# When the output matmuls of a head start relative to the state chain and the decode-token state update

A Trainium2 kernel in raw Bass, reviewed for correctness before it was run.

## The reference

~~~python
import math
import jax, jax.numpy as jnp
from jax import lax
import numpy as np
D_MODEL = 2048
BATCH = 1
SEQ = 512
DEPTH = 2
DEC_BATCH = 8
DEC_SEQ = 1
PAST_LEN = 4096
PAGE_SIZE = 128
HEAD_DIM = 128
H_HG = 4
H_ML = 6
H_RT = 6
W_HG = H_HG * HEAD_DIM
W_ML = H_ML * HEAD_DIM
W_RT = H_RT * HEAD_DIM
D_MIX = W_HG + W_ML + W_RT
CONV_W = 4
HG_CHUNK = 16
CHUNK = 64
ROPE_BASE = 10000.0
EPS = 1e-6
COL_SIZES = (W_HG, W_HG, W_HG,
             W_ML, W_ML, W_ML, H_ML, H_ML,
             W_RT, W_RT, W_RT,
             D_MIX)
N_IN = sum(COL_SIZES)
kernel_name = 'hymba_hgrn2_mlstm_retnet_step'
def _rmsnorm(x, g):
    xf = x.astype(jnp.float32)
    y = xf * lax.rsqrt(jnp.mean(xf * xf, axis=-1, keepdims=True) + EPS)
    return (y * g.astype(jnp.float32)).astype(x.dtype)
def _to_heads(x, n_heads):
    b, t, _ = x.shape
    return x.reshape(b, t, n_heads, -1).transpose(0, 2, 1, 3).astype(jnp.float32)
def _to_chunks(x, chunk):
    b, h, t = x.shape[:3]
    x = x.reshape((b, h, t // chunk, chunk) + x.shape[3:])
    return jnp.moveaxis(x, 2, 0)
def _from_chunks(x):
    n, b, h, c = x.shape[:4]
    return jnp.moveaxis(x, 0, 2).reshape((b, h, n * c) + x.shape[4:])
def _head_norm(o, gain, center):
    if center:
        o = o - jnp.mean(o, axis=-1, keepdims=True)
    o = o * lax.rsqrt(jnp.mean(o * o, axis=-1, keepdims=True) + EPS)
    b, h, t, d = o.shape
    return o.transpose(0, 2, 1, 3).reshape(b, t, h * d) * gain.astype(jnp.float32)
def _rope(x, pos):
    half = x.shape[-1] // 2
    inv_freq = ROPE_BASE ** (-jnp.arange(half, dtype=jnp.float32) / half)
    ang = pos[:, None] * inv_freq[None, :]
    cos, sin = jnp.cos(ang), jnp.sin(ang)
    x1, x2 = x[..., :half], x[..., half:]
    return jnp.concatenate([x1 * cos - x2 * sin, x1 * sin + x2 * cos], axis=-1)
def _hgrn2_chunked(q, k, v, log_f, s0):
    t = q.shape[2]
    chunk = math.gcd(t, HG_CHUNK)
    mask = jnp.tril(jnp.ones((chunk, chunk), dtype=bool))
    def body(s, inp):
        qc, kc, vc, gc = inp
        b = jnp.cumsum(gc, axis=2)
        inter = jnp.einsum('bhtk,bhkv->bhtv', qc * jnp.exp(b), s)
        diff = b[:, :, :, None, :] - b[:, :, None, :, :]
        decay = jnp.exp(jnp.where(mask[:, :, None], diff, -jnp.inf))
        a = jnp.einsum('bhtk,bhsk,bhtsk->bhts', qc, kc, decay)
        intra = jnp.einsum('bhts,bhsv->bhtv', a, vc)
        b_last = b[:, :, -1:, :]
        s_new = (jnp.exp(b_last[:, :, 0, :])[..., None] * s
                 + jnp.einsum('bhsk,bhsv->bhkv', kc * jnp.exp(b_last - b), vc))
        return s_new, inter + intra
    s_fin, o = lax.scan(body, s0.astype(jnp.float32),
                        (_to_chunks(q, chunk), _to_chunks(k, chunk),
                         _to_chunks(v, chunk), _to_chunks(log_f, chunk)))
    return _from_chunks(o), s_fin
def _mlstm_chunked(q, k, v, ig, lf, c0, n0, m0):
    t = q.shape[2]
    chunk = math.gcd(t, CHUNK)
    mask = jnp.tril(jnp.ones((chunk, chunk), dtype=bool))
    def body(carry, inp):
        c, n, m = carry
        qc, kc, vc, ic, fc = inp
        b = jnp.cumsum(fc, axis=-1)
        d = jnp.where(mask, b[..., :, None] - b[..., None, :] + ic[..., None, :], -jnp.inf)
        m_inter = b + m[..., None]
        m_t = jnp.maximum(m_inter, jnp.max(d, axis=-1))
        inter_w = jnp.exp(m_inter - m_t)
        sc = jnp.einsum('bhtk,bhsk->bhts', qc, kc) * jnp.exp(d - m_t[..., None])
        num = (inter_w[..., None] * jnp.einsum('bhvk,bhtk->bhtv', c, qc)
               + jnp.einsum('bhts,bhsv->bhtv', sc, vc))
        den = inter_w * jnp.einsum('bhk,bhtk->bht', n, qc) + jnp.sum(sc, axis=-1)
        h = num / jnp.maximum(jnp.abs(den), jnp.exp(-m_t))[..., None]
        b_last = b[..., -1]
        w_s = b_last[..., None] - b + ic
        m_new = jnp.maximum(b_last + m, jnp.max(w_s, axis=-1))
        decay_c = jnp.exp(b_last + m - m_new)
        w_s = jnp.exp(w_s - m_new[..., None])
        c_new = decay_c[..., None, None] * c + jnp.einsum('bhs,bhsv,bhsk->bhvk', w_s, vc, kc)
        n_new = decay_c[..., None] * n + jnp.einsum('bhs,bhsk->bhk', w_s, kc)
        return (c_new, n_new, m_new), h
    (c_f, n_f, m_f), o = lax.scan(
        body, (c0.astype(jnp.float32), n0.astype(jnp.float32), m0.astype(jnp.float32)),
        (_to_chunks(q, chunk), _to_chunks(k, chunk), _to_chunks(v, chunk),
         _to_chunks(ig, chunk), _to_chunks(lf, chunk)))
    return _from_chunks(o), c_f, n_f, m_f
def _retention_chunked(q, k, v, s0):
    t, n_heads = q.shape[2], q.shape[1]
    chunk = math.gcd(t, CHUNK)
    mask = jnp.tril(jnp.ones((chunk, chunk), dtype=bool))
    log_g = jnp.log1p(-(2.0 ** (-5.0 - jnp.arange(n_heads, dtype=jnp.float32))))
    j = jnp.arange(chunk, dtype=jnp.float32)
    inter_d = jnp.exp(log_g[:, None] * (j + 1.0))
    rel = jnp.where(mask, j[:, None] - j[None, :], 0.0)
    intra_d = jnp.where(mask, jnp.exp(log_g[:, None, None] * rel), 0.0)
    state_d = jnp.exp(log_g[:, None] * (chunk - 1.0 - j))
    chunk_d = jnp.exp(log_g * chunk)
    def body(s, inp):
        qc, kc, vc = inp
        inter = inter_d[None, :, :, None] * jnp.einsum('bhtk,bhkv->bhtv', qc, s)
        sc = jnp.einsum('bhtk,bhsk->bhts', qc, kc) * intra_d[None]
        intra = jnp.einsum('bhts,bhsv->bhtv', sc, vc)
        s_new = (chunk_d[None, :, None, None] * s
                 + jnp.einsum('bhsk,bhsv->bhkv', kc * state_d[None, :, :, None], vc))
        return s_new, inter + intra
    s_fin, o = lax.scan(body, s0.astype(jnp.float32),
                        (_to_chunks(q, chunk), _to_chunks(k, chunk), _to_chunks(v, chunk)))
    return _from_chunks(o), s_fin
def _layer(x, c, pos, state, lb, g_norm, w_ada, b_ada, w_in, conv_w, conv_b,
           b_i, b_f, skip, w_gn, w_out):
    hg_s, ml_c, ml_n, ml_m, ml_conv, rt_s = state
    t = x.shape[1]
    mod = jax.nn.silu(c) @ w_ada + b_ada
    shift, scale, gate = jnp.split(mod, 3, axis=-1)
    h = _rmsnorm(x, g_norm) * (1.0 + scale[:, None, :]) + shift[:, None, :]
    cols = jnp.split(h @ w_in, np.cumsum(COL_SIZES)[:-1].tolist(), axis=-1)
    hq, hf, hi, mq, mk, mv, mi, mf, rq, rk, rv, z = cols
    lb_h = lb.reshape(H_HG, 1, HEAD_DIM).astype(jnp.float32)
    a = _to_heads(hf, H_HG)
    log_f = jnp.logaddexp(jnp.log(lb_h), jnp.log1p(-lb_h) + jax.nn.log_sigmoid(a))
    k_hg = (1.0 - lb_h) * jax.nn.sigmoid(-a)
    o_hg, hg_s_new = _hgrn2_chunked(_to_heads(hq, H_HG) * HEAD_DIM ** -0.5, k_hg,
                                    _to_heads(hi, H_HG), log_f, hg_s)
    qk_raw = jnp.concatenate([mq, mk], axis=-1)
    xpad = jnp.concatenate([ml_conv.astype(qk_raw.dtype), qk_raw], axis=1)
    conv = conv_b + sum(xpad[:, j:j + t, :] * conv_w[j] for j in range(CONV_W))
    new_conv = xpad[:, t:, :]
    q_c, k_c = jnp.split(jax.nn.silu(conv), 2, axis=-1)
    ig = (mi + b_i).astype(jnp.float32).transpose(0, 2, 1)
    lf = jax.nn.log_sigmoid((mf + b_f).astype(jnp.float32)).transpose(0, 2, 1)
    o_ml, ml_c_new, ml_n_new, ml_m_new = _mlstm_chunked(
        _to_heads(q_c, H_ML), _to_heads(k_c, H_ML) * HEAD_DIM ** -0.5, _to_heads(mv, H_ML),
        ig, lf, ml_c, ml_n, ml_m)
    q_r = _rope(_to_heads(rq, H_RT), pos)
    k_r = _rope(_to_heads(rk, H_RT), pos) * HEAD_DIM ** -0.5
    o_rt, rt_s_new = _retention_chunked(q_r, k_r, _to_heads(rv, H_RT), rt_s)
    o = jnp.concatenate([
        _head_norm(o_hg, w_gn[:W_HG], False),
        _head_norm(o_ml, w_gn[W_HG:W_HG + W_ML], True) + skip * q_c.astype(jnp.float32),
        _head_norm(o_rt, w_gn[W_HG + W_ML:], True)], axis=-1)
    o = o.astype(x.dtype) * jax.nn.silu(z)
    y = x + gate[:, None, :] * (o @ w_out)
    return y, (hg_s_new, ml_c_new, ml_n_new, ml_m_new, new_conv, rt_s_new)
def setup_inputs(seed: int = 0) -> dict:
    key = jax.random.key(seed)
    ks = jax.random.split(key, 24)
    def nrm(k, shape, s):
        return s * jax.random.normal(k, shape, dtype=jnp.float32)
    return {
        'x_prompt': nrm(ks[0], (BATCH, SEQ, D_MODEL), 1.0),
        'x_sample': nrm(ks[1], (DEC_BATCH, DEC_SEQ, D_MODEL), 1.0),
        'state_hgrn': nrm(ks[2], (DEPTH, DEC_BATCH, H_HG, HEAD_DIM, HEAD_DIM), 0.5),
        'state_mlstm_C': nrm(ks[3], (DEPTH, DEC_BATCH, H_ML, HEAD_DIM, HEAD_DIM), 0.5),
        'state_mlstm_n': nrm(ks[4], (DEPTH, DEC_BATCH, H_ML, HEAD_DIM), 0.5),
        'state_mlstm_m': nrm(ks[5], (DEPTH, DEC_BATCH, H_ML), 1.0),
        'state_mlstm_conv': nrm(ks[6], (DEPTH, DEC_BATCH, CONV_W - 1, 2 * W_ML), 1.0),
        'state_ret': nrm(ks[7], (DEPTH, DEC_BATCH, H_RT, HEAD_DIM, HEAD_DIM), 0.5),
        'c_prompt': nrm(ks[8], (BATCH, D_MODEL), 1.0),
        'c_sample': nrm(ks[9], (DEC_BATCH, D_MODEL), 1.0),
        'g_norm': 1.0 + nrm(ks[10], (DEPTH, D_MODEL), 0.02),
        'w_ada': nrm(ks[11], (DEPTH, D_MODEL, 3 * D_MODEL), 0.5 * D_MODEL ** -0.5),
        'b_ada': nrm(ks[12], (DEPTH, 3 * D_MODEL), 0.02),
        'w_in': nrm(ks[13], (DEPTH, D_MODEL, N_IN), D_MODEL ** -0.5),
        'hgrn_lb': nrm(ks[14], (DEPTH, W_HG), 1.0),
        'mlstm_conv_w': nrm(ks[15], (DEPTH, CONV_W, 2 * W_ML), CONV_W ** -0.5),
        'mlstm_conv_b': nrm(ks[16], (DEPTH, 2 * W_ML), 0.02),
        'mlstm_b_i': nrm(ks[17], (DEPTH, H_ML), 0.1),
        'mlstm_b_f': jnp.linspace(3.0, 6.0, H_ML, dtype=jnp.float32)[None, :] + nrm(ks[18], (DEPTH, H_ML), 0.1),
        'mlstm_skip': 1.0 + nrm(ks[19], (DEPTH, W_ML), 0.02),
        'w_gn': 1.0 + nrm(ks[20], (DEPTH, D_MIX), 0.02),
        'w_out': nrm(ks[21], (DEPTH, D_MIX, D_MODEL), D_MIX ** -0.5),
        'g_final': 1.0 + nrm(ks[22], (D_MODEL,), 0.02),
    }
def reference(x_prompt, x_sample, state_hgrn, state_mlstm_C, state_mlstm_n, state_mlstm_m,
              state_mlstm_conv, state_ret, c_prompt, c_sample, g_norm, w_ada, b_ada, w_in,
              hgrn_lb, mlstm_conv_w, mlstm_conv_b, mlstm_b_i, mlstm_b_f, mlstm_skip, w_gn,
              w_out, g_final):
    f32 = jnp.float32
    lb_cum = jnp.cumsum(jax.nn.softmax(hgrn_lb.astype(f32), axis=0), axis=0)
    lb_all = lb_cum - lb_cum[0:1]
    b_p, t_p = x_prompt.shape[0], x_prompt.shape[1]
    t_s = x_sample.shape[1]
    pos_p = jnp.arange(t_p, dtype=f32)
    pos_s = PAST_LEN + jnp.arange(t_s, dtype=f32)
    init_p = (jnp.zeros((b_p, H_HG, HEAD_DIM, HEAD_DIM), f32),
              jnp.zeros((b_p, H_ML, HEAD_DIM, HEAD_DIM), f32),
              jnp.zeros((b_p, H_ML, HEAD_DIM), f32),
              jnp.zeros((b_p, H_ML), f32),
              jnp.zeros((b_p, CONV_W - 1, 2 * W_ML), x_prompt.dtype),
              jnp.zeros((b_p, H_RT, HEAD_DIM, HEAD_DIM), f32))
    yp, ys = x_prompt, x_sample
    new_p, new_s = [], []
    for l in range(DEPTH):
        lw = (g_norm[l], w_ada[l], b_ada[l], w_in[l], mlstm_conv_w[l], mlstm_conv_b[l],
              mlstm_b_i[l], mlstm_b_f[l], mlstm_skip[l], w_gn[l], w_out[l])
        yp, sp = _layer(yp, c_prompt, pos_p, init_p, lb_all[l], *lw)
        st_l = (state_hgrn[l], state_mlstm_C[l], state_mlstm_n[l], state_mlstm_m[l],
                state_mlstm_conv[l], state_ret[l])
        ys, ss = _layer(ys, c_sample, pos_s, st_l, lb_all[l], *lw)
        new_p.append(sp)
        new_s.append(ss)
    y_prompt = _rmsnorm(yp, g_final)
    y_sample = _rmsnorm(ys, g_final)
    hgrn_p = jnp.stack([s[0] for s in new_p])
    mlstm_C_p = jnp.stack([s[1] for s in new_p])
    mlstm_n_p = jnp.stack([s[2] for s in new_p])
    mlstm_m_p = jnp.stack([s[3] for s in new_p])
    mlstm_conv_p = jnp.stack([s[4] for s in new_p])
    ret_p = jnp.stack([s[5] for s in new_p])
    hgrn_s = jnp.stack([s[0] for s in new_s])
    mlstm_C_s = jnp.stack([s[1] for s in new_s])
    mlstm_n_s = jnp.stack([s[2] for s in new_s])
    mlstm_m_s = jnp.stack([s[3] for s in new_s])
    mlstm_conv_s = jnp.stack([s[4] for s in new_s])
    ret_s = jnp.stack([s[5] for s in new_s])
    return (y_prompt, y_sample, hgrn_p, mlstm_C_p, mlstm_n_p, mlstm_m_p, mlstm_conv_p, ret_p,
            hgrn_s, mlstm_C_s, mlstm_n_s, mlstm_m_s, mlstm_conv_s, ret_s)
_drawn_inputs = setup_inputs
def setup_inputs(seed=0):
    import zlib
    import numpy as np
    out = dict(_drawn_inputs(seed))
    spreads = {}
    factors = {'mlstm_skip': 8.0, 'w_gn': 8.0, 'g_final': 2.826}
    for name, (base, spread) in spreads.items():
        noise = np.random.default_rng([zlib.crc32(name.encode()), seed]).standard_normal(out[name].shape)
        drawn = base * np.exp(spread * noise) if base else spread * noise
        out[name] = __import__('jax').numpy.asarray(drawn.astype(out[name].dtype))
    for name, factor in factors.items():
        out[name] = (out[name] * factor).astype(out[name].dtype)
    return out
~~~

## The kernel before

This version passed the check below.

Parts that the change does not touch are left out, as marked.

~~~python
from contextlib import ExitStack
import numpy as np
import concourse.bass as bass
from concourse import mybir
F32 = mybir.dt.float32
F32R = mybir.dt.float32r
U8 = mybir.dt.uint8
ALU = mybir.AluOpType
ACT = mybir.ActivationFunctionType
P = 128
DEPTH, D, T, NS, HD = 2, 2048, 512, 8, 128
KB = D // P
TOK = T + NS
HALF = TOK // 2
QUART = TOK // 4
CH = 128
NC = T // CH
H_HG, H_ML, H_RT = 4, 6, 6
NH = H_HG + H_ML + H_RT
W_HG, W_ML, W_RT = H_HG * HD, H_ML * HD, H_RT * HD
COL_HG = (W_HG, 0, 2 * W_HG)
COL_ML = (3 * W_HG, 3 * W_HG + W_ML, 3 * W_HG + 2 * W_ML)
COL_GATES = 3 * W_HG + 3 * W_ML
COL_RT = tuple(COL_GATES + 2 * H_ML + j * W_RT for j in range(3))
COL_Z = COL_GATES + 2 * H_ML + 3 * W_RT
CONV_W = 4
PAD = CONV_W - 1
EPS = 1e-6
SCALE = HD ** -0.5
PAST = 4096
LEVELS = 7
ADA_N = 512
ADA_GROUPS = 2 * D // ADA_N
ADA_K = 2
ADA_PIECES = KB // ADA_K
ADA_SLOTS = 5
ADA_PAIRS = ADA_GROUPS * ADA_PIECES // 2
ADA_LATE = 2
FIRST_PIECES = 32
FIRST_BLOCKS = ((0, 4), (4, 4), (8, 4), (12, 4))
FIRST_K = 4
SESSIONS = (16, 12)
SESSION_K = 4
GATE_PIECES = KB // ADA_K
RAW = 4
LOW_CUT = 4
LOW_FIRST = 4
TILES = 4 * NH + KB
R_GN, R_SKIP, R_CW = 0, NH, NH + H_ML
R_CB = R_CW + CONV_W * 2 * H_ML
R_NORM = R_CB + 2 * H_ML
R_LB = R_NORM + KB
N_PRM = R_LB + DEPTH * H_HG
N_BIAS = 3 * KB + KB
C_ID, C_NEG = 0, 128
C_SUM = 256
C_ONE = C_SUM + 9
C_PAIR = C_ONE + 128
N_CST = C_PAIR + 2
HC_D, HC_IN, HC_ST, HC_CD, HC_G = 0, 128, 640, 641, 645
N_HC = 653
GR = 98
KINDS = ["rt"] + ["hg"] * H_HG + ["ml"] * H_ML + ["rt"] * (H_RT - 1)
FIRST_ML = KINDS.index("ml")
BASE = {"hg": 0, "ml": H_HG, "rt": H_HG + H_ML}
COUNT = {"hg": H_HG, "ml": H_ML, "rt": H_RT}
COLS = {"hg": COL_HG, "ml": COL_ML, "rt": COL_RT}
STORES = {"hg": 2, "ml": 6, "rt": 2}
# ... lines 69 to 105 left out
def program(nc, x_cols, c_cols_d, prm_d, w_tiles, wo_tiles, w_gates, ada_first, conv_cols, st_hg, st_c, st_n, st_m, st_conv, st_rt,
# ... lines 107 to 109 left out
    with ExitStack() as ctx:
        def sb(name, *shape, dt=F32):
            return ctx.enter_context(nc.sbuf_tensor(name, list(shape), dt))
        def sem(name):
            return ctx.enter_context(nc.semaphore(name))
        pj = ctx.enter_context(nc.psum_tensor("pj", [P, 4, 512], F32))
        mx = ctx.enter_context(nc.psum_tensor("mx", [P, 4, 512], F32))
        cst = sb("cst", P, N_CST)
        lmask = sb("lmask", P, LEVELS * 128, dt=U8)
        with nc.sbuf_tensor("rows", [P, 2 * KB * TOK], F32) as rows_t:
# ... lines 120 to 130 left out
        with nc.sbuf_tensor("whi_third", [P, LEVELS * T], F32R) as third_t:
# ... lines 132 to 141 left out
        with nc.sbuf_tensor("wlo_third", [P, KB * P], F32R) as wlo_third:
            pass
        ss2 = sb("ss", P, 2, NS, HD)
        apart = sb("apart", P, 3, 4 * 32)
        big = lev[:, 4:6, :].rearrange("p a b -> p (a b)")
# ... lines 147 to 151 left out
        with nc.sbuf_tensor("spare_piece", [P, D], F32) as spare_t:
# ... lines 153 to 185 left out
        y_kept = nc.dram_tensor("y_kept", [DEPTH, P, KB * TOK], F32, kind="Internal").ap()
        v_kept = nc.dram_tensor("v_kept", [HD, NS], F32, kind="Internal").ap()
        rows_kept = nc.dram_tensor("rows_kept", [DEPTH, 2 * H_ML, T], F32, kind="Internal").ap()
# ... lines 189 to 225 left out
        ps = {n: sem("p_" + n) for n in ("score", "tr", "u", "o", "back", "ostr")}
        vs = {n: sem("v_" + n) for n in ("qk", "a", "chain", "ss", "ho", "blk", "lev", "pred",
                                         "conv_q", "conv_k", "ls", "lsz", "r", "qd", "osc", "nrow", "kw", "d1", "var")}
        as_ = {n: sem("a_" + n) for n in ("vt", "kt", "sr", "apart", "l1", "kk", "cvk",
# ... lines 230 to 245 left out
        FIN = [(b, m) for b in (0, 1, 4, 2, 3) for m in range(4)]
        FIN_EARLY = 8
        FIN_BANKS = (mx[:, 0], mx[:, 1], pj[:, 0], pj[:, 1], mx[:, 2], pj[:, 2], pj[:, 3])
# ... lines 249 to 259 left out
        def scorec(l, h, x):
            per = [LEVELS + 1 if k == "hg" else 1 for k in KINDS]
            return l * sum(per) + sum(per[:h]) + x
        def fold(m):
# ... lines 264 to 314 left out
        def _(e):
# ... lines 316 to 346 left out
            for l in range(DEPTH):
# ... lines 348 to 353 left out
                e.dma_start(conv_old[l], st_conv[l, :, 1:PAD, :]).then_inc(stored, 16)
                state = {"hg": (st_hg, hg_s), "ml": (st_c, c_s), "rt": (st_rt, rt_s)}
                def fetch(h):
                    kind, i, n, g, _t = head_of(l, h)
# ... lines 358 to 360 left out
                    if kind == "ml":
                        e.dma_start(cvc2[:, g % 2].rearrange("p j r -> p (j r)"), conv_cols[l, i]).then_inc(hist_in[g % 2], 16)
                        for s in range(2):
                            e.dma_start(nr2[s:GR:32, g % 2, :], st_n[l, s::2, i, :]).then_inc(nrow_in[g % 2], 16)
                    if kind == "rt" and g:
                        e.dma_start(hc2[:, g % 2, :], hc_d[i]).then_inc(hc_in[g % 2], 16)
                def store(h):
# ... lines 368 to 373 left out
                    if kind == "ml":
                        e.wait_ge(as_["cvk"], n + 1)
                        e.dma_start(conv_new[l, i], cvk[:].rearrange("p j r -> p (j r)")).then_inc(stored, 16)
                    e.wait_ge(vs["ss"], g + 1)
                    e.dma_start(state[kind][1][l, :, i].rearrange("b k v -> k b v"), ss2[:, g % 2]).then_inc(stored, 16)
                    if kind == "ml":
# ... lines 380 to 382 left out
                        e.dma_start(n_p[l, 0, i:i + 1].rearrange("h d -> d h"), st[:, NC - 1, HD:HD + 1],
                                    allow_slow_non_contiguous=True).then_inc(stored, 16)
                    e.wait_ge(vs["chain"], g + 1)
                    out = {"hg": hg_p, "ml": c_p, "rt": rt_p}[kind]
                    e.dma_start(out[l, 0, i], st[:, NC - 1, 0:HD]).then_inc(stored, 16)
                if l == 0:
# ... lines 389 to 393 left out
                for h in range(NH):
# ... lines 395 to 439 left out
                    for j in range(2):
                        if (l, h, j) == (0, 0, 0):
                            continue
                        if j == 1 and kind != "ml":
                            e.wait_ge(v_saved, 16 * (plain_before(g) + 1))
                            e.wait_ge(head_done, g + 1)
                            e.wait_ge(ps["score"], scorec(l, h, LEVELS + 1 if kind == "hg" else 1))
                            e.dma_start(big, v_kept.rearrange("d s -> (d s)").partition_broadcast(P)).then_inc(v_in, 16)
                        if h + 1 < NH:
# ... lines 449 to 457 left out
                def y_load(n):
                    if n < 2:
                        e.wait_ge(vs["qk"], (l + 1) * NH)
                    elif n < 6:
                        e.wait_ge(head_done, (l + 1) * NH + 1)
                    else:
# ... lines 464 to 558 left out
        def _(e):
# ... lines 560 to 583 left out
            for l in range(DEPTH):
# ... lines 585 to 656 left out
                def tile(t, j, g, hooks):
                    tile_wait(t + j, j, g)
                    for part in range(8):
                        last = quarter(j % 2, part, parts=8)
                        if part == 7:
                            last.then_inc(tile_done, 1)
                        elif part % 2 and j == 3 and g % NH == NH - 1:
                            last.then_inc(z_quarter, 1)
                        for hook in hooks.get(part, ()):
# ... lines 666 to 804 left out
                def hooks_of(h):
                        kind, i, n, g, t = head_of(l, h)
                        ss, hc = ss2[:, g % 2], hc2[:, g % 2]
                        def sample_rows():
                            e.wait_ge(vs["qk"], g + 1)
                            e.wait_ge(as_["apart"], n + 1)
                            for j, at in enumerate((1, 2, 0)):
                                last = tr(mx[0:GR, 3, j * HD:(j + 1) * HD], apart[:, at, 0:GR], P)
                            return last
                        def v_rows():
                            e.wait_ge(taken, ht(g, 2))
                            for c in range(NC):
                                tr(mx[:, 1, c * HD:(c + 1) * HD], v[:, c * CH:(c + 1) * CH], P)
                        def k_rows():
                            kw = kdec(LEVELS) if kind == "hg" else k
                            for c in range(NC):
                                last = tr(mx[:, 2, c * HD:(c + 1) * HD], kw[:, c * CH:(c + 1) * CH], P)
                            return last
                        def rows():
                            if kind == "hg":
                                e.wait_ge(vs["kw"], n + 1)
                                e.wait_ge(vs["a"], g + 1)
                            else:
                                e.wait_ge(vs["qk"], g + 1)
                                if h >= FIRST_ML:
                                    e.wait_ge(gate_added, l * SESSIONS[0] + min(session_of(h, 3), SESSIONS[l]))
                            v_rows()
                            last = k_rows()
                            if kind == "ml":
                                last = sample_rows()
                            last.then_inc(ps["tr"], 1)
                        def scores():
                            e.wait_ge(vs["qk"], g + 1)
                            if h == 0:
                                e.wait_ge(taken, ht(g, 2))
                            if kind == "ml":
                                e.wait_ge(as_["dt"], n + 1)
                                e.wait_ge(vs["qd"], n + 1)
                            for c in range(NC):
                                last = e.matmul(mx[:, 0, c * CH:(c + 1) * CH], k[:, c * CH:(c + 1) * CH],
                                                q[:, c * CH:(c + 1) * CH], start=True, stop=True)
                            last.then_inc(ps["score"], 1)
                        def level_scores(vs_range):
                            def run():
                                for lv in vs_range:
                                    if lv < 0:
                                        e.wait_ge(as_["kk"], n + 1)
                                        e.wait_ge(taken, ht(g, 1))
                                    else:
                                        e.wait_ge(vs["lev"], n * LEVELS + (lv + 1))
                                    if lv >= 3:
                                        e.wait_ge(vs["pred"], n * (LEVELS + 1) + (lv - 2))
                                    bank = (lv + 1) % 4
                                    for c in range(NC):
                                        for b in range(1 if lv + 1 == LEVELS else 2):
                                            s0 = c * CH + 64 * b
                                            t0_ = s0 + 64 if lv + 1 == LEVELS else s0
                                            key = k if lv < 0 else kdec(lv)
                                            query = x1[:, PAD + t0_:PAD + t0_ + 64] if lv < 0 else qd[:, t0_:t0_ + 64]
                                            last = e.matmul(mx[64 * b:64 * b + 64, bank, 64 * c:64 * c + 64],
                                                            key[:, s0:s0 + 64], query, start=True, stop=True)
                                    last.then_inc(ps["score"], 1)
                            return run
                        def states_u():
                            e.wait_ge(vs["a"], g + 1)
                            e.wait_ge(as_["vt"], g + 1)
                            e.wait_ge(as_["kt"], g + 1)
                            if kind == "ml":
                                e.wait_ge(vs["blk"], n + 1)
                                e.wait_ge(as_["sr"], n + 1)
                            w = HD + 1 if kind == "ml" else HD
                            for c in range(NC):
                                last = e.matmul(mx[:, c, 0:w], kt[:, c, :], vt[:, c, 0:w], start=True, stop=True)
                            if kind == "ml":
                                for j in range(4):
                                    r = slice(32 * j, 32 * j + 2)
                                    last = e.matmul(mx[:, j, 256:512], sw[r, :], big[r, 0:256], start=True, stop=True)
                            last.then_inc(ps["u"], 1)
                        def outputs():
                            e.wait_ge(vs["ss"], g + 1)
                            w = HD + 1 if kind == "ml" else HD
                            for c in range(NC):
                                out = mx[:, c, 0:w]
                                last = e.matmul(out, a[:, c, :], vt[:, c, 0:w], start=True, stop=(c == 0))
                                if c:
                                    last = e.matmul(out, qd[:, c * CH:(c + 1) * CH], st[:, c - 1, 0:w], start=False, stop=True)
                            if kind == "ml":
                                for j in range(4):
                                    r = slice(32 * j, 32 * j + 2)
                                    last = e.matmul(mx[:, j, 256:512], ones[r, :], q_pairs[r, :], start=True, stop=True)
                            else:
                                qs = x1[:, PAD + T:PAD + TOK] if kind == "hg" else q[:, T:TOK]
                                for j in range(4):
                                    last = e.matmul(mx[32 * j:32 * j + 2, 3, 256:512], qs[:, 2 * j:2 * j + 2],
                                                    ss[:, 2 * j:2 * j + 2, :].rearrange("p s v -> p (s v)"),
                                                    start=True, stop=True)
                            last.then_inc(ps["o"], 1)
                        def ml_os():
                            e.wait_ge(vs["osc"], n + 1)
                            for j in range(4):
                                last = turn(mx[32 * j:32 * j + 2, 2, 0:HD], sm[:, 40 + 2 * j:42 + 2 * j], P)
                            last.then_inc(ps["ostr"], 1)
                        def back():
                            e.wait_ge(vs["ho"], g + 1)
                            for c in range(NC):
                                tr(mx[:, 2, c * CH:(c + 1) * CH], ho[:, c, :], P)
                            tr(mx[:, 3, 0:GR], hos[0:GR, :], GR).then_inc(ps["back"], 1)
                        if kind == "hg":
                            own = ({}, {2: (level_scores((-1, 0)),),
                                        **{lv + 2: (level_scores((lv,)),) for lv in range(1, 6)}},
                                   {0: (level_scores((6,)),), 2: (rows,), 4: (states_u,), 7: (outputs,)})
                            return own, {5: (back,)}
                        if kind == "ml" and session_of(h, 0) >= SESSIONS[l]:
                            return ({}, {}, {2: (scores, rows), 5: (states_u,)}), {0: (outputs,), 3: (ml_os,), 7: (back,)}
                        if kind == "ml":
                            return ({}, {}, {1: (scores, rows), 4: (states_u,), 7: (outputs,)}), {3: (ml_os,), 7: (back,)}
                        if g == 0:
                            return ({}, {}, {(2, 1): (scores, rows)}), {2: (states_u,), 4: (outputs,), 8: (back,)}
                        return ({}, {}, {1: (scores, rows), 3: (states_u,), 7: (outputs,)}), {5: (back,)}
                for h in range(NH):
                    kind, i, n, g, t = head_of(l, h)
                    own, late = hooks_of(h)
                    if h == 1:
                        own[0][4 if g == 1 else 1] = (gate_rows_project,)
                        own[0][7 if g == 1 else 4] = (forget_rows,)
                        if g == 1:
                            own[0][2] = hooks_of(0)[1][8]
                        own[1][2] = (lambda: e.wait_ge(gsem["a1"], l + 1),) + own[1][2]
                    if h == FIRST_ML - 1:
                        own[0][3] = (gate_columns,)
                        own[1][2] = (lambda: e.wait_ge(gsem["col"], l + 1),) + own[1][2]
                    if h >= FIRST_ML:
                        for j, part, x in ((0, 5, 0), (1, 2, 1), (1, 7, 2)):
                            own[j][part] = own[j].get(part, ()) + (lambda x=x: gate_session(h, x),)
                    if h == 0 and l:
                        third(t + 2, g)
                    if g == 0:
                        by_pass(t + 3, 1, own[2])
                    else:
                        for j in range(1 if h else 3, 4):
                            tile(t, j, g, own[j - 1])
                    if h + 1 < NH:
                        tile(t + 4, 0, g + 1, late)
                def out_part(n, part):
                    if part == 0:
                        e.wait_ge(lo_done, t0 + 4 * NH + n + 1)
                        if n >= 2:
                            e.wait_ge(out_added, l * KB + n - 1)
                        else:
                            e.wait_ge(taken, (l + 1) * NH * 4 + n + 1)
                    last = quarter(n % 2, part, (lambda kb: o_ready(e, l, kb)) if n == 0 else None)
                    if part == 3:
                        last.then_inc(tile_done, 1)
                for n in range(2):
                    for part in range(3):
                        out_part(n, part)
                        if (n, part) == (1, 0):
                            late[5][0]()
                            for c in range(l, 4):
# ... lines 964 to 997 left out
            def turned(i):
# ... lines 999 to 1001 left out
                if before:
                    fin_freed(e, before[-1])
                elif fin_place(i) > 4:
                    e.wait_ge(out_added, DEPTH * KB)
                n = NS if b == 4 else P
# ... lines 1007 to 1041 left out
        def _(e):
# ... lines 1043 to 1081 left out
            for l in range(DEPTH):
# ... lines 1083 to 1135 left out
                def head(h):
                        kind, i, n, g, t0 = head_of(l, h)
                        hc = hc2[:, g % 2]
                        def take(j, dst, off, scale=1.0, swapped=None, kept=None):
# ... lines 1140 to 1152 left out
                            if h or j > 1:
                                high(t + 2, (t + 2) // 2 + 1, j % 2)
                            elif j == (0 if l else 1):
                                high(t0 + 3, (t0 + 3) // 2 + 1, 1)
                        def by_four(ap):
                            return ap.rearrange("p m (j x) -> p m j x", x=ap.shape[2] // 4)[:, :, :, 0:2]
                        def rows(scaled):
# ... lines 1160 to 1173 left out
                            else:
                                last = act(kt, mx[:, 2, :].rearrange("p (c d) -> p c d", c=NC), ACT.Copy,
                                           scale=hc[:, HC_ST:HC_ST + 1] if scaled == "rt" else 1.0)
                            last.then_inc(as_["kt"], 1)
                        def keep_v():
# ... lines 1179 to 1187 left out
                        def silu(dst, src, name, count):
# ... lines 1189 to 1191 left out
                            act(dst, dst, ACT.Exp).then_inc(as_["silu"], 1)
                        if kind == "rt":
                            if g:
                                take(0, x0, PAD, swapped=t3)
# ... lines 1196 to 1199 left out
                            e.wait_ge(hc_in[g % 2], 16 * same_parity(g))
                            rows("rt")
                        elif kind == "ml":
                            take(0, x0, PAD)
                            e.wait_ge(vs["r"], n + 1)
# ... lines 1205 to 1213 left out
                        else:
# ... lines 1215 to 1228 left out
                            take(2, v, 0, kept=keep_v)
                            rows("hg")
                        e.wait_ge(head_done, g + 1)
                        if h + 1 == NH:
# ... lines 1233 to 1273 left out
        def _(e):
# ... lines 1275 to 1288 left out
            M, A_, S_, MAX, MIN = ALU.mult, ALU.add, ALU.subtract, ALU.max, ALU.min
# ... lines 1290 to 1318 left out
            for l in range(DEPTH):
# ... lines 1320 to 1347 left out
                for part, (first, count) in enumerate(FIRST_BLOCKS if l == 0 else ((0, 8), (8, 8))):
                    ks = slice(first, first + count)
                    hs = hs_all[:, ks]
                    if l == 0:
# ... lines 1352 to 1360 left out
                        e.drain().then_inc(hn_ready, 2)
                    elif part:
                        e.wait_ge(ada_sum, ADA_GROUPS + 1)
                        tt(mod[:, 2 * KB:2 * KB + 4, :], mx[:, 3, 18 * KB:18 * KB + 36].rearrange("p (k s) -> p k s", s=9),
# ... lines 1365 to 1440 left out
                def gate_diagonals():
                    G = slice(0, H_ML)
# ... lines 1443 to 1471 left out
                for h in range(NH):
# ... lines 1473 to 1476 left out
                        kind, i, n, g, _t = head_of(l, h)
                        ss, hc, nr = ss2[:, g % 2], hc2[:, g % 2], nr2[:, g % 2]
                        gain = prm[:, R_GN + BASE[kind] + i:R_GN + BASE[kind] + i + 1]
                        def log_sigmoid(dst, src, name):
# ... lines 1481 to 1492 left out
                        def conv(j, dst, name):
# ... lines 1494 to 1504 left out
                            e.drain().then_inc(vs[name], 1)
                        if kind == "rt":
                            chunk_decay, token_decay = hc[:, HC_CD:HC_CD + NC], hc[:, HC_G:HC_G + NS]
                            e.wait_ge(hc_in[g % 2], 16 * same_parity(g))
# ... lines 1509 to 1520 left out
                            e.drain().then_inc(vs["a"], 1)
                        elif kind == "ml":
                            chunk_decay, token_decay = gcol[:, i, 3, :], gsb[:, i, :]
                            e.wait_ge(rows_in, 32 * (n + 1))
# ... lines 1525 to 1550 left out
                        else:
# ... lines 1552 to 1558 left out
                                tt(new[:, :, 0, :], old[:, :, 0, :], folded(m, 1), M)
                                e.tensor_copy(new[:, :, 1, :], old[:, :, 1, :])
                            def q_step(m):
                                w = paired(qd[:], m)
                                tt(w[:, :, 1, :], w[:, :, 1, :], folded(m, 0), M)
                            e.wait_ge(as_["l1"], n + 1)
                            f = x0[:, PAD:PAD + TOK]
                            stt(t2[:], f, 0.0, t1[:], MIN, S_)
                            e.drain()
                            tt(t4[:], t2[:], f, S_)
                            e.drain().then_inc(vs["d1"], 1)
                            e.wait_ge(as_["kk"], n + 1)
                            ts(t3[:], t3[:], lbv[:, 1, i:i + 1], lbv[:, 0, i:i + 1], M, A_)
                            e.drain()
                            for m in range(1, LEVELS + 1):
                                tt(fold(m), fold(m - 1)[:, 0::2], fold(m - 1)[:, 1::2], M)
                                if m <= 4:
                                    k_step(m)
                                e.drain()
                            e.memset(a[64:128, :, 0:64], 0.0)
                            if h == FIRST_ML - 1:
                                gate_copies()
                            e.wait_ge(taken, ht(g, 1))
                            tt(qd[:], x1[:, PAD:PAD + T], t3[:, 0:T], M)
                            e.drain().then_inc(vs["lev"], 1)
                            e.sem_inc(vs["qk"], 1)
                            for lv in range(LEVELS):
                                e.wait_ge(ps["score"], scorec(l, h, lv + 2))
                                q_step(lv + 1)
                                e.drain().then_inc(vs["lev"] if lv + 1 < LEVELS else vs["kw"], 1)
                                for x in (-1, 0) if lv == 0 else (lv,):
                                    bank = mx[:, (x + 1) % 4, 0:256].rearrange("p (c t) -> p c t", c=NC)
                                    for b in range(1 if x + 1 == LEVELS else 2):
                                        r = slice(64 * b, 64 * b + 64)
                                        if x < 0:
                                            tt(a[r, :, r], bank[r], bc(ident[r, r], 1, NC), M)
                                        elif x + 1 == LEVELS:
                                            e.tensor_copy(a[0:64, :, 64:128], bank[r])
                                        else:
                                            mk = lmask[r, 128 * x + 64 * b:128 * x + 64 * b + 64]
                                            e.copy_predicated(a[r, :, r], bc(mk, 1, NC), bank[r])
                                    e.drain().then_inc(vs["pred"], 1)
                                if 1 <= lv <= 3:
                                    k_step(lv + 4)
                                    e.drain()
                            e.sem_inc(vs["a"], 1)
                        if h == 3:
                            gate_diagonals()
                        def low_first(kbs):
                            for kb in kbs:
                                e.wait_ge(o_hi, l * KB + kb + 1)
                                tt(hl[:, kb, :], o[:, kb, :], hh[:, kb, :].bitcast(F32), S_).then_inc(o_lo_first, 1)
                        if kind == "ml":
                            e.wait_ge(as_["sr"], n + 1)
                            ts(sw[0:GR], sr[0:GR, 2, :], gs[0:GR, i, 1:2], None, M)
                            e.memset(vt[:, :, HD:HD + 1], 1.0)
                            blocks(sr[0:GR, 1, :], big[0:GR, 0:256])
                            e.drain().then_inc(vs["blk"], 1)
                        e.wait_ge(state_in[g % 2], (g // 2 + 1) * 16)
                        tt(ss, ss, bc(token_decay, 2, HD), M)
                        if kind == "ml":
                            blocks(sr[0:GR, 0, :], q_pairs[0:GR, :])
                        e.drain()
                        if h + 1 == NH:
                            low_first(range(LOW_FIRST // 2))
                        def outer():
                            e.wait_ge(v_in, 16 * (plain_before(g) + 1))
                            vb = big.rearrange("p (d s) -> p d s", s=NS)
                            tt(vb, vb, bc(k[:, T:TOK], 1, HD), M)
                            e.drain()
                            tt(ss, ss, vb.rearrange("p d s -> p s d"), A_)
                            e.drain()
                        if kind == "hg":
                            outer()
                        e.wait_ge(ps["u"], g + 1)
                        e.wait_ge(stored, 16 * stores_before(g))
                        w = HD + 1 if kind == "ml" else HD
                        for c in range(NC):
                            uc = mx[:, c, 0:w]
                            if c == 0:
                                e.tensor_copy(st[:, 0, 0:w], uc)
                            else:
                                stt(st[:, c, 0:w], st[:, c - 1, 0:w], chunk_decay[:, c:c + 1], uc, M, A_)
                            e.drain()
                        e.drain().then_inc(vs["chain"], 1)
                        ss4 = ss.rearrange("p (j s) v -> p j (s v)", s=2)
                        if kind == "ml":
                            tt(ss4, ss4, mx[:, 0:4, 256:512], A_)
                        elif kind == "rt":
                            outer()
                        e.drain().then_inc(vs["ss"], 1)
                        if kind == "ml":
                            kn = t3[0:GR, HD:2 * HD]
                            ts(kn, sr[0:GR, 1, :], gs[0:GR, i, 1:2], None, M)
                            e.drain()
                            e.wait_ge(nrow_in[g % 2], 32 * same_parity(g))
                            stt(nr[0:GR], nr[0:GR], gs[0:GR, i, 0:1], kn, M, A_)
                            e.drain().then_inc(vs["nrow"], 1)
                            e.tensor_tensor_reduce(out=t3[0:GR, 0:HD], in0=nr[0:GR], in1=sr[0:GR, 0, :], scale=1.0, scalar=0.0,
                                                   op0=M, op1=A_, accum_out=sm[0:GR, 63:64])
                            e.drain()
                        if h + 1 == NH:
                            low_first(range(LOW_FIRST // 2, LOW_FIRST))
                        e.wait_ge(ps["o"], g + 1)
                        if kind == "ml":
                            den, den2 = sm[:, 34:38], sm[:, 20:24]
                            tt(big.rearrange("p (j n) -> p j n", j=4), ss4, mx[:, 0:4, 256:512], M)
                            e.tensor_copy(ho, mx[:, 0:NC, 0:HD])
                            e.tensor_copy(den, mx[:, 0:NC, HD])
                            e.drain()
                            e.reduce_sum(sm[:, 40:48], big.rearrange("p (s d) -> p s d", s=NS), axis=mybir.AxisListType.X)
                            absolute(den, den)
                            e.drain().then_inc(vs["osc"], 1)
                            tt(den, den, gcol[:, i, 2, :], MAX)
                            absolute(sm[0:GR, 63:64], sm[0:GR, 63:64])
                            e.drain()
                            e.reciprocal(den, den)
                            tt(sm[0:GR, 63:64], sm[0:GR, 63:64], gs[0:GR, i, 2:3], MAX)
                            e.drain()
                            tt(den2, den, den, M)
                            e.reciprocal(sm[0:GR, 63:64], sm[0:GR, 63:64])
                            e.drain()
                            e.wait_ge(ps["ostr"], n + 1)
                            ts(hos[0:GR], mx[0:GR, 2, 0:HD], sm[0:GR, 63:64], None, M)
                        else:
                            e.tensor_copy(ho, mx[:, 0:NC, 0:HD])
                            tt(big[0:GR, 0:256].rearrange("p (s d) -> p s d", s=2),
                               mx[0:GR, 3, 256:512].rearrange("p (s d) -> p s d", s=2), bc(pair, 2, HD), M)
                            e.drain()
                            tt(hos[0:GR], big[0:GR, 0:HD], big[0:GR, HD:2 * HD], A_)
                        e.drain()
                        for c in range(NC + 1):
                            r = slice(0, P if c < NC else GR)
                            e.bn_stats(bst[r, c, :], ho[:, c, :] if c < NC else hos[0:GR])
                        e.drain()
                        for c in range(NC + 1):
                            r = slice(0, P if c < NC else GR)
                            e.bn_aggr(bag[r, c, :], bst[r, c, :])
                        e.drain()
                        if kind == "ml":
                            tt(bag[:, 0:NC, 1], bag[:, 0:NC, 1], den2, M)
                            e.drain()
                        for r, cs in ((slice(0, P), slice(0, NC)), (slice(0, GR), slice(NC, NC + 1))):
                            mean, var = bag[r, cs, 0], bag[r, cs, 1]
                            if kind == "hg":
                                tt(mean, mean, mean, M)
                                e.drain()
                                tt(var, var, mean, A_)
                                e.drain()
                            ts(var, var, EPS, None, A_)
                        e.drain().then_inc(vs["var"], 1)
                        e.wait_ge(as_["lgz"], g + 1)
                        log_sigmoid(zw[:], z[:], "lsz")
                        e.wait_ge(as_["rs"], g + 1)
                        if kind == "ml":
                            tt(rstd[:, 0:NC], rstd[:, 0:NC], den, M)
                            e.drain()
                        for c in range(NC + 1):
                            r = slice(0, P if c < NC else GR)
                            hc_ = ho[:, c, :] if c < NC else hos[0:GR]
                            if kind == "hg":
                                ts(hc_, hc_, rstd[r, c:c + 1], None, M)
                            else:
# ... lines 1722 to 1829 left out
_IN = ["state_hgrn", "state_mlstm_C", "state_mlstm_n", "state_mlstm_m", "state_mlstm_conv", "state_ret",
# ... lines 1831 to 1834 left out
_OUT = [(1, T, D), (NS, 1, D)] + _states(1) + _states(NS)
CONV_P, CONV_S, C_P = 6, 12, 3
_STORED = list(_OUT)
# ... lines 1838 to 1846 left out
def kernel(**inputs):
# ... lines 1848 to 1852 left out
    for name, arr in given:
        arr = np.ascontiguousarray(arr)
        arrays["in_" + name] = arr
        args.append(nc.dram_tensor("in_" + name, arr.shape, mybir.dt.from_np(arr.dtype), kind="ExternalInput").ap())
    for i, shape in enumerate(_STORED):
        args.append(nc.dram_tensor(f"out_{i}", shape, F32, kind="ExternalOutput").ap())
# ... lines 1859 to 1862 left out
~~~

## The change

The tensor engine used to hold all of a head's output matmuls until the decode-token states were updated (`vs["ss"]`). The prompt outputs need only `a`, `vt`, `qd` and the chunk states `st`, so they now start at `vs["chain"]`, and only the decode-token matmuls wait for `vs["ss"]`. For HGRN heads the vector engine's `outer()` update moves behind the chain, as it already was for retention heads. The chain then finishes earlier, and the update overlaps with the prompt outputs.

~~~diff
--- before.py
+++ after.py
@@ -880,15 +880,16 @@
                                     r = slice(32 * j, 32 * j + 2)
                                     last = e.matmul(mx[:, j, 256:512], sw[r, :], big[r, 0:256], start=True, stop=True)
                             last.then_inc(ps["u"], 1)
                         def outputs():
-                            e.wait_ge(vs["ss"], g + 1)
+                            e.wait_ge(vs["chain"], g + 1)
                             w = HD + 1 if kind == "ml" else HD
                             for c in range(NC):
                                 out = mx[:, c, 0:w]
                                 last = e.matmul(out, a[:, c, :], vt[:, c, 0:w], start=True, stop=(c == 0))
                                 if c:
                                     last = e.matmul(out, qd[:, c * CH:(c + 1) * CH], st[:, c - 1, 0:w], start=False, stop=True)
+                            e.wait_ge(vs["ss"], g + 1)
                             if kind == "ml":
                                 for j in range(4):
                                     r = slice(32 * j, 32 * j + 2)
                                     last = e.matmul(mx[:, j, 256:512], ones[r, :], q_pairs[r, :], start=True, stop=True)
@@ -1627,10 +1628,8 @@
                             tt(vb, vb, bc(k[:, T:TOK], 1, HD), M)
                             e.drain()
                             tt(ss, ss, vb.rearrange("p d s -> p s d"), A_)
                             e.drain()
-                        if kind == "hg":
-                            outer()
                         e.wait_ge(ps["u"], g + 1)
                         e.wait_ge(stored, 16 * stores_before(g))
                         w = HD + 1 if kind == "ml" else HD
                         for c in range(NC):
@@ -1643,9 +1642,9 @@
                         e.drain().then_inc(vs["chain"], 1)
                         ss4 = ss.rearrange("p (j s) v -> p j (s v)", s=2)
                         if kind == "ml":
                             tt(ss4, ss4, mx[:, 0:4, 256:512], A_)
-                        elif kind == "rt":
+                        else:
                             outer()
                         e.drain().then_inc(vs["ss"], 1)
                         if kind == "ml":
                             kn = t3[0:GR, HD:2 * HD]
~~~

## The check

The check is the build for the chip, then a run in the instruction-level simulator with its race detector on. The run must end, and the outputs must be finite and agree with the reference within bounds. The ways it can end:

A. it passes
B. a data race: two accesses to the same memory (SBUF, PSUM or DRAM) that nothing orders, a PSUM bank conflict among them
C. a semaphore race: a wait that different increments can meet, or an increment or clear that is not ordered with a wait and can change what the wait sees
D. deadlock or hang: instructions wait on each other for ever, whether the build finds the cycle, the simulator stops, or the run times out
E. NaN or inf turns up in an output or on the way
F. wrong values: finite, but they differ from the reference by more than the check allows
G. a read of memory that was never written or still holds another tile's data, or an access out of bounds
H. the build refuses the kernel: no space, an operand or instruction that the hardware rules do not allow, or a check of the builder such as low-precision accumulation
I. the chip stops the program with an error

## The review, before the run

**PSUM banks of `mx` between `chain` and `ss` (highest risk).** After `e.drain().then_inc(vs["chain"], 1)` the vector engine still runs, for an mLSTM head, `tt(ss4, ss4, mx[:, 0:4, 256:512], A_)`. That reads columns 256–511 of banks 0, 1, 2 and 3 on all 128 partitions. `states_u` put the decode-token outer products there.

The old `outputs` waited for `vs["ss"]`, raised by the drain after that read. The new one waits only for `vs["chain"]`, raised before it. It then issues `e.matmul(out, a[:, c, :], vt[:, c, 0:w], start=True, ...)` with `out = mx[:, c, 0:w]`, w = 129 and c = 0..3. These are writes to the same four banks and all four quadrants.

The bytes are disjoint: 0–128 against 256–511. The banks are not. The Trainium skill's page on PSUM says that a TensorE write and a VectorE access on one bank and quadrant collide even at disjoint columns. It asks for guarding by bank and quadrant. The `start=True` matmul also clears the written-bits of the whole 2 KiB bank, including the columns being read, though not their data.

Another edge could order the two. After `chain`, the tensor engine's next wait is `vs["ss"]`, now behind all seven prompt matmuls. `ps["u"]`, `vs["a"]`, `as_["vt"]` and `as_["kt"]` are all earlier. Tile work between `states_u` (part 4) and `outputs` (part 7) delays the tensor engine, but delay is not order. The read covers 1024 fp32 elements per partition, about 1.1 µs at one element per cycle, so the window is wide. It exists in each of the six mLSTM heads of both layers.

**HGRN and retention heads.** After `chain` the vector engine runs only `outer()`, which touches `big`, `k` and `ss` in SBUF. No bank of `mx` is read, so the early matmuls are safe there.

**Operands of the early matmuls.** `st` is fully written before the drain that raises `chain`. `a`, `vt` and the ones column were waited for in `states_u` through `vs["a"]`, `as_["vt"]` and `vs["blk"]`. `qd` was finished before `scores` or `rows`. Safe.

**Overwriting `u` in columns 0–128.** The chain reads each `uc` before its final drain, so waiting for `chain` covers this read-then-write hazard.

**Decode-token matmuls.** They still follow `vs["ss"]`, so `ss`, `q_pairs` and the old columns 256–511 are ready or consumed. Each c > 0 pair is finished before a later `start=True` clears that bank's bits.

**`big` in the moved HGRN `outer()`.** The load waits for `ps["score"]` at LEVELS + 1, and the next load waits for `head_done`. Consuming it later on the in-order vector queue is the retention order already in use. Safe.

**Counts.** `vs["chain"]` and `vs["ss"]` each rise once per head, by the vector engine only, and g runs over both layers. Waits at g + 1 match, and nothing clears them.

**Deadlock.** `chain` needs `ps["u"]` and earlier heads' stores. `ss` needs `v_in`, whose load depends on score, `v_saved` and the previous head. Neither needs this head's `ps["o"]`. No cycle.

**Numerics and shapes.** The arithmetic and accumulation order within each product are unchanged. In a run without a collision the values would match.

**Least trust.** The mLSTM branch `tt(ss4, ss4, mx[:, 0:4, 256:512], A_)` against the first loop of `outputs`. The remaining doubt is whether the detector flags disjoint columns of one bank or only shared bytes.

Chances: A 17, B 76, C 1, D 1, E 1, F 2, G 1, H 0, I 1.

Forecast: B.

## The result

The version failed with a data race.

~~~text
PsumBankConflict: PSUM bank conflict (core 0): PE WRITE(mx) and the earlier DVE READ(mx) both use PSUM bank 4, partitions 0-31, and nothing orders them: the earlier instruction is DVE instruction #544 and engine PE is only synchronized with DVE instructions through #543. Two engines may not access one 2048-byte PSUM bank within the same 32-partition quadrant at the same time, reads included and whether or not their bytes overlap (here partitions 0-127 on DVE and 0-127 on PE): the bank is one single-ported RAM per partition and the hardware does not arbitrate. On trn2 the NEFF runs to completion and NRT reports TRAINIUM_NC_ERROR_TYPE_PSUM_COLLISION (NRT_EXEC_COMPLETED_WITH_ERR, code 1004), a colliding read can return corrupted data and a colliding Activation or DVE write is mostly dropped; measured for every pairing of a PE write, an Activation read or write and a DVE read or write in one block, clean across quadrants and across banks. Order the two with a semaphore wait, or put them on different banks. (neuron-cc's scheduler fences such pairs, in a pass concourse does not run; Tile serializes the accesses to each PSUM bank.)
Prior Instruction I-25189 : DVE TensorTensor out=[dt.float32@ss_set+1024:[[2048, 128], [1, 1024]]] in=[dt.float32@ss_set+1024:[[2048, 128], [1, 1024]], dt.float32@mx_set+256:[[2048, 128], [512, 4], [1, 256]]] op=AluOpType.add 
Current Instruction I-5847 :  PE Matmult wait:S[v_chain]>=6 out=[dt.float32@mx_set:[[2048, 128], [1, 129]]] in=[dt.float32@xv_set+1046:[[2606, 128], [1, 129]], dt.float32@t1_set:[[520, 128], [1, 128]]] start_tensor_calc=True stop_tensor_calc=True tile_size=(128, 128) tile_position=(0, 0) 
~~~

## The repair

A later version passed the same check. Against the failing version:

~~~diff
--- before.py
+++ after.py
@@ -875,26 +875,27 @@
                             w = HD + 1 if kind == "ml" else HD
                             for c in range(NC):
                                 last = e.matmul(mx[:, c, 0:w], kt[:, c, :], vt[:, c, 0:w], start=True, stop=True)
                             if kind == "ml":
                                 for j in range(4):
                                     r = slice(32 * j, 32 * j + 2)
                                     last = e.matmul(mx[:, j, 256:512], sw[r, :], big[r, 0:256], start=True, stop=True)
                             last.then_inc(ps["u"], 1)
                         def outputs():
-                            e.wait_ge(vs["chain"], g + 1)
+                            e.wait_ge(vs["ss" if kind == "ml" else "chain"], g + 1)
                             w = HD + 1 if kind == "ml" else HD
                             for c in range(NC):
                                 out = mx[:, c, 0:w]
                                 last = e.matmul(out, a[:, c, :], vt[:, c, 0:w], start=True, stop=(c == 0))
                                 if c:
                                     last = e.matmul(out, qd[:, c * CH:(c + 1) * CH], st[:, c - 1, 0:w], start=False, stop=True)
-                            e.wait_ge(vs["ss"], g + 1)
+                            if kind != "ml":
+                                e.wait_ge(vs["ss"], g + 1)
                             if kind == "ml":
                                 for j in range(4):
                                     r = slice(32 * j, 32 * j + 2)
                                     last = e.matmul(mx[:, j, 256:512], ones[r, :], q_pairs[r, :], start=True, stop=True)
                             else:
                                 qs = x1[:, PAD + T:PAD + TOK] if kind == "hg" else q[:, T:TOK]
                                 for j in range(4):
                                     last = e.matmul(mx[32 * j:32 * j + 2, 3, 256:512], qs[:, 2 * j:2 * j + 2],
                                                     ss[:, 2 * j:2 * j + 2, :].rearrange("p s v -> p (s v)"),
~~~

## Which parts matter

Each of these was run through the same check:

- only the part of the repair at lines 884 to 884 (from `e.wait_ge(vs["chain"], g + 1)`) of the failing version: passed the check
- only the part of the repair at lines 891 to 891 (from `e.wait_ge(vs["ss"], g + 1)`) of the failing version: failed with a data race, as before

## Why

**The fault.** In an mLSTM head, `states_u` puts the decode-token outer products in `mx[:, j, 256:512]`. The vector engine consumes them after it has raised `chain`:

- `e.drain().then_inc(vs["chain"], 1)`
- `tt(ss4, ss4, mx[:, 0:4, 256:512], A_)`
- `e.drain().then_inc(vs["ss"], 1)`

Before the change, `outputs` opened with `e.wait_ge(vs["ss"], g + 1)`, so the tensor engine started after that read. The change opens it with `e.wait_ge(vs["chain"], g + 1)`, which is satisfied before the read. The `vs["ss"]` wait now stands after the first loop, whose matmuls write `mx[:, c, 0:w]` for c = 0 to 3. The columns are disjoint (0–128 against 256–511), but the four banks and all four quadrants are the same.

**How the message comes about.** The PE instruction carries `wait:S[v_chain]>=6`, so g + 1 = 6 and g = 5. `KINDS` is one "rt", four "hg", then "ml", so index 5 is the first mLSTM head of the first layer.

Its output is 129 columns wide (HD + 1) at offset 0 of `mx`, with start and stop both set. That is the c = 0 matmul. `pj` is declared before `mx` and takes four banks, so `mx[:, 0]` being bank 4 fits.

The earlier access reads `mx_set+256:[[2048, 128], [512, 4], [1, 256]]`, which is `mx[:, 0:4, 256:512]`. It writes `ss_set+1024`, the odd slot of `ss2`, as g % 2 = 1 requires. The tool says PE is synchronized through DVE #543 and the read is #544. That fits a `chain` drain directly in front of the `tt`.

HGRN and retention heads do not have this pair. Between `chain` and `ss` they run only `outer()` and drains; `outer()` touches `big`, `k` and `ss` in SBUF.

**The repair.** Line 884 removes the fault: `e.wait_ge(vs["ss" if kind == "ml" else "chain"], g + 1)`. An mLSTM head again starts its outputs only after the drain that follows the `tt`, while the other kinds keep the early start. This part alone passed. It is a cure, because a real semaphore edge now runs from the end of the read to the first write.

Line 891 puts the second wait under `if kind != "ml":`. With line 884 in place it only drops a wait already met. Alone it failed as before. By the code it then leaves mLSTM heads with no `vs["ss"]` wait in `outputs` at all, so the second loop's writes to columns 256–511 would be unguarded too.

The move of `outer()` behind the chain for HGRN heads has nothing to do with the failure. The repair keeps it and passes.

**Not settled.** The report names one pair. By the printed code the later mLSTM heads and the other three banks appear to have the same hole, but no message shows them. Whether the two accesses would overlap in time, what values would result, and what the early start gains were not run.

## On a chip

It would do harm whenever the two accesses overlap in time. The Trainium skill's page on PSUM reports that a TensorE write and a VectorE read in one bank and quadrant raise `PSUM_COLLISION` (status 1004) even at disjoint columns, and that colliding reads mostly return wrong data, which here would go into the decode-token mLSTM state `ss`. Whether they would overlap in this schedule is not shown: the tile work between `states_u` and `outputs` delays the write but does not order it after the read.

## The review in hindsight

The forecast was right, in letter and in cause. The deciding step was to list what the vector engine still does between `chain` and `ss`, separately for each head kind. It found `tt(ss4, ss4, mx[:, 0:4, 256:512], A_)` and set it against the four banks written by the first loop of `outputs`.

Two more steps closed the case. The review compared banks instead of columns, and it searched the tensor engine's other waits for an edge that might order the pair. It refused to count the tile work in between as order: "delay is not order".

One gap is small. It describes `outputs` only at part 7, but mLSTM heads with `session_of(h, 0) >= SESSIONS[l]` run `states_u` at part 5 and `outputs` at part 0 of the late tile. The printed code shows no ordering edge on that path either, though `tile_wait`, which runs in between, is not printed.

Its remaining doubt, whether disjoint columns of one bank are flagged, is answered by the tool text: "whether or not their bytes overlap".

Its judgement that the moved HGRN `outer()` is safe is supported by the repaired version, which keeps it and passes.

## What to carry to other kernels

When a wait is moved to an earlier semaphore, list everything the producing engine does between the two increments, for every kind of trip, and check each access among it, in SBUF as well as PSUM, against what the waiter now starts. Compare PSUM accesses by bank and 32-partition quadrant, reads included: as the Trainium skill's page on PSUM states, accesses by two engines to disjoint columns of one bank and quadrant still collide when they overlap in time. An early start that is safe for one branch may need the later semaphore in another; here, choosing the semaphore by head kind was enough to pass.
